# A change to a kernel

A Trainium2 kernel in raw Bass for eight cores. Each change is traced through the code before it is run; then its result is given, and at the end why.

## The inputs

From the reference program:

~~~python
D_MODEL = 1024
BATCH = 1
SEQ = 1024
DEPTH = 1
PLE_DIM = 256
EPS = 1e-6
RG_WIDTH = 512
RG_BLOCKS = 8
RG_BLOCK_DIM = RG_WIDTH // RG_BLOCKS
RG_CONV = 4
RG_C = 8.0
FOX_HEADS = 8
FOX_HEAD_DIM = 64
FOX_WIDTH = FOX_HEADS * FOX_HEAD_DIM
FOX_QBLOCK = 128
FOX_F_BIAS = 3.0
ML_HEADS = 4
ML_HEAD_DIM = 128
ML_WIDTH = ML_HEADS * ML_HEAD_DIM
ML_CHUNK = 128
ML_F_BIAS = 3.0
MIX_WIDTH = RG_WIDTH + FOX_WIDTH + ML_WIDTH
IN_SIZES = (RG_WIDTH, RG_WIDTH,
            FOX_WIDTH, FOX_WIDTH, FOX_WIDTH, FOX_HEADS, FOX_WIDTH,
            ML_WIDTH, ML_WIDTH, ML_WIDTH, ML_HEADS, ML_HEADS, ML_WIDTH, ML_WIDTH)
IN_WIDTH = sum(IN_SIZES)
kernel_name = "hybrid_rglru_fox_mlstm_parallel_heads"
_drawn_inputs = setup_inputs
def setup_inputs(seed: int = 0) -> dict:
    key = jax.random.key(seed)
    ks = jax.random.split(key, 20)
    def nrm(k, shape, scale):
        return scale * jax.random.normal(k, shape, jnp.float32)
    u = jax.random.uniform(ks[10], (DEPTH, RG_WIDTH), jnp.float32, minval=0.9, maxval=0.999)
    a0 = u ** (1.0 / RG_C)
    rg_lambda = jnp.log(a0) - jnp.log1p(-a0)
    return {
        "x": nrm(ks[0], (BATCH, SEQ, D_MODEL), 1.0),
        "p": nrm(ks[1], (DEPTH, BATCH, SEQ, PLE_DIM), 1.0),
        "norm_g": 1.0 + nrm(ks[2], (DEPTH, D_MODEL), 0.02),
        "w_in": nrm(ks[3], (DEPTH, D_MODEL, IN_WIDTH), D_MODEL ** -0.5),
        "rg_conv_w": nrm(ks[4], (DEPTH, RG_CONV, RG_WIDTH), RG_CONV ** -0.5),
        "rg_conv_b": nrm(ks[5], (DEPTH, RG_WIDTH), 0.01),
        "rg_wa": nrm(ks[6], (DEPTH, RG_BLOCKS, RG_BLOCK_DIM, RG_BLOCK_DIM), RG_BLOCK_DIM ** -0.5),
        "rg_ba": nrm(ks[7], (DEPTH, RG_WIDTH), 0.01),
        "rg_wx": nrm(ks[8], (DEPTH, RG_BLOCKS, RG_BLOCK_DIM, RG_BLOCK_DIM), RG_BLOCK_DIM ** -0.5),
        "rg_bx": nrm(ks[9], (DEPTH, RG_WIDTH), 0.01),
        "rg_lambda": rg_lambda,
        "fox_b_f": FOX_F_BIAS + nrm(ks[11], (DEPTH, FOX_HEADS), 0.5),
        "fox_q_g": 1.0 + nrm(ks[12], (DEPTH, FOX_HEAD_DIM), 0.02),
        "fox_k_g": 1.0 + nrm(ks[13], (DEPTH, FOX_HEAD_DIM), 0.02),
        "ml_b_i": nrm(ks[14], (DEPTH, ML_HEADS), 0.5),
        "ml_b_f": ML_F_BIAS + nrm(ks[15], (DEPTH, ML_HEADS), 0.5),
        "w_out": nrm(ks[16], (DEPTH, MIX_WIDTH, D_MODEL), (MIX_WIDTH ** -0.5) * ((2 * DEPTH) ** -0.5)),
        "ple_norm_g": 1.0 + nrm(ks[17], (DEPTH, D_MODEL), 0.02),
        "w_ple_gate": nrm(ks[18], (DEPTH, D_MODEL, D_MODEL), D_MODEL ** -0.5),
        "w_ple": nrm(ks[19], (DEPTH, PLE_DIM, D_MODEL), 0.5 * PLE_DIM ** -0.5),
    }
def setup_inputs(seed=0):
    import zlib
    import numpy as np
    out = dict(_drawn_inputs(seed))
    spreads = {}
    factors = {'rg_conv_b': 4.632,
     'rg_ba': 64.0,
     'rg_bx': 64.0,
     'fox_b_f': 25.064,
     'fox_q_g': 8.0,
     'fox_k_g': 8.0,
     'ml_b_f': 21.477,
     'ple_norm_g': 64.0}
    for name, (base, spread) in spreads.items():
        noise = np.random.default_rng([zlib.crc32(name.encode()), seed]).standard_normal(out[name].shape)
        drawn = base * np.exp(spread * noise) if base else spread * noise
        out[name] = __import__('jax').numpy.asarray(drawn.astype(out[name].dtype))
    for name, factor in factors.items():
        out[name] = (out[name] * factor).astype(out[name].dtype)
    return out
~~~

## The kernel

This version passes the check below. Parts that the changes do not touch are left out, as marked.

~~~python
from contextlib import ExitStack
import concourse.bass as bass
from concourse import mybir
ALU = mybir.AluOpType
ACT = mybir.ActivationFunctionType
AX_X = mybir.AxisListType.X
F32 = mybir.dt.float32
FR = mybir.dt.float32r
CORES = 8
P = 128
S = 1024
D = 1024
KD = D // P
HALF = 512
NB = S // P
OWN = NB - 1
OWN0 = OWN * P
PLE = 256
KP = PLE // P
EPS = 1e-6
KB = 1024
BIG = 1e30
RG_T = 4
RG_C = 8.0
FOX_H, FOX_D = 8, 64
FOX_R = FOX_D + 1
ML_H = 4
CH = 128
CV = CH + 2
NG = 16
ALL_GROUPS = ("fox_v", "rg_x", "ml_a", "ml_b", "fox_k")
OWN_GROUPS = ("ml_q", "fox_q", "ml_o", "ml_gate", "rg_gate", "fox_gate")
RING, OWN_RING = 10, 4
N_MAIN = KD * len(ALL_GROUPS)
TAIL = [("in", 5, k) for k in range(KD)] + [("ple", h, k) for h in range(2) for k in range(KP)]
TAIL += [("w_out", r, h) for r in (8, 9, 10, 11, 0, 1, 2, 3, 4, 5) for h in range(2)]
TAIL += [("w_out", r, h) for h in range(2) for r in (6, 7)]
N_TAIL = len(TAIL)
TAIL += [("w_gate", r, h) for r in range(4, 8) for h in range(2)]
TAIL_LAST = {KD - 1: 1, KD + KP - 1: 2, KD + 2 * KP - 1: 3}
T_GATE = N_MAIN + len(TAIL) - 8
AHEAD = 5
LATE = [("w_gate", r, h) for r in range(4) for h in range(2)]
OWN_STEPS = [("in", g, k) for g in range(5) for k in range(KD)]
O_RG = 4 * KD
BESIDE = [("own", O_RG + j) for j in range(4)] + [("tail", j) for j in range(4)]
BESIDE += [("own", O_RG + 4), ("tail", 4), ("own", O_RG + 5), ("own", O_RG + 6), ("tail", 5), ("own", O_RG + 7), ("tail", 6),
           ("tail", 7)]
BESIDE += [("tail", n) for n in range(KD, N_TAIL)]
N_BESIDE = len(BESIDE) - 4
H_ORDER = [i // 2 + KD // 2 * (i % 2) for i in range(KD)]
OWN_LAST = {KD * g + KD - 1: g + 1 for g in range(5)}
OWN_AT = {
    1: {24 + 4 * i: i for i in range(KD)},
    2: {7 + 3 * i: 8 + i for i in range(KD)},
    3: {},
    4: {**{1 + 3 * i: 16 + i for i in range(KD)}, **{28 + 2 * i: 24 + i for i in range(KD)}},
}
SCORES_AT = (7, 10, 13, 16, 19, 22, 25, 28)
C_NG, C_PG, C_CW, C_CB, C_BA, C_BX, C_LAM, C_QG, C_KG, C_TINY, C_EPS, C_VP = 0, 8, 16, 32, 36, 40, 44, 48, 49, 50, 51, 52
N_PRM = 60
G_BIAS, G_VALID, G_PAD, G_KEEP = 0, 16, 24, 32
N_GC = 96
RD, RA = 12, 14
MD = 8
GD_RAW, GD_LOGS, GD_WEIGHTS, GD_MAXIMA, N_GD = 4, 8, 22, 26, 32
def bc(ap, n):
    return ap.unsqueeze(2).broadcast_to([ap.shape[0], ap.shape[1], n])
def bc1(ap, n):
    return ap.unsqueeze(1).broadcast_to([ap.shape[0], n, ap.shape[1]])
def chunks(group, first=0, end=KD):
    return range(KD * group + first, KD * group + end)
def main_freed(n):
    g, k = divmod(n, KD)
    if n >= N_MAIN:
        i = n - N_MAIN
        return ("last", TAIL_LAST[i]) if i in TAIL_LAST else ("tail", i + 1 - sum(1 for j in TAIL_LAST if j < i))
    if g == 0:
        return ("unit", KD) if k == KD - 1 else ("step", k + 1)
    if g == 1:
        return ("unit", KD + k + 1) if k % 2 else ("step", KD - 1 + k // 2 + 1)
    return ("unit", KD * (g + 1)) if k == KD - 1 else ("step", KD - 1 + RG_T + (KD - 1) * (g - 2) + k + 1)
def own_freed(j):
    if j in OWN_LAST:
        return "unit", OWN_LAST[j]
    return "step", j + 1 - sum(1 for i in OWN_LAST if i < j)
def load_order():
    order = [("main", n) for n in range(KD, RING)] + [("own", j) for j in range(OWN_RING)]
    order += [("main", n + RING) for n in range(KD)]
    for g in range(1, len(ALL_GROUPS)):
        for i in range(NB * KD):
            unit, k = divmod(i, KD)
            if g == 1 and unit % 2 and k in (3, 7):
                order.append(("main", KD + unit - 1 + k // 4 + RING))
            if g > 1 and unit == NB - 1:
                order.append(("main", KD * g + k + RING))
            if i in OWN_AT[g]:
                order.append(("own", OWN_AT[g][i] + OWN_RING))
    for i, (kind, n) in enumerate(BESIDE):
        if i == SCORES_AT[-1]:
            order += [("late", n) for n in range(len(LATE))]
        order.append(("main", N_MAIN + n + RING) if kind == "tail" else ("own", n + OWN_RING))
    order += [("main", N_MAIN + n + RING) for n in range(N_TAIL, len(TAIL))]
    return [(kind, n) for kind, n in order if n < {"main": N_MAIN + len(TAIL), "own": len(OWN_STEPS), "late": len(LATE)}[kind]]
def hybrid(nc, io):
    ctx = ExitStack()
    with ctx:
        BASE = 16512
        top = nc.sbuf_usable_end
        ctx.enter_context(nc.sbuf_tensor("arena", [P, (top - BASE - 96) // 4], F32))
        def at(name, shape, dt, off):
            size = 4
            for n in shape[1:]:
                size *= n
            assert BASE + off + size <= top, (name, off, size)
            return nc.alloc_sbuf_tensor_at(name, shape, dt, offset=BASE + off)
        def sem(name):
            return ctx.enter_context(nc.semaphore(name))
        xh = at("xh", [P, KD, S], FR, 0)
        xl = at("xl", [P, KD, S], FR, 32 * KB)
        o = 64 * KB
        main_h = [at(f"main_h{i}", [P, HALF], FR, o + 4 * KB * i) for i in range(RING)]
        main_l = [at(f"main_l{i}", [P, HALF], FR, o + 4 * KB * i + 2 * KB) for i in range(RING)]
        main_raw = [at(f"main_raw{i}", [P, HALF], F32, o + 4 * KB * i + 2 * KB) for i in range(RING)]
        o += 4 * KB * RING
        own_h = [at(f"own_h{i}", [P, HALF], FR, o + 4 * KB * i) for i in range(OWN_RING)]
        own_l = [at(f"own_l{i}", [P, HALF], FR, o + 4 * KB * i + 2 * KB) for i in range(OWN_RING)]
        own_raw = [at(f"own_raw{i}", [P, HALF], F32, o + 4 * KB * i + 2 * KB) for i in range(OWN_RING)]
        o += 4 * KB * OWN_RING
        RK = o
        xraw = [at(f"xraw{n}", [P, HALF], F32, RK + 2 * KB * n) for n in range(2 * KD)]
        zx = [at(f"zx{c}", [P, S], F32, RK + 4 * KB * c) for c in range(3)]
        xc = [at(f"xc{i}", [P, S], F32, RK + (12 + 4 * i) * KB) for i in range(2)]
        ra = at("ra", [P, S], F32, RK + 20 * KB)
        ri = at("ri", [P, S], F32, RK + 24 * KB)
        wad = at("wad", [P, 2, RG_T, P], F32, RK + 28 * KB)
        keys = at("keys", [FOX_R, FOX_H, S], F32, RK)
# ... lines 138 to 140 left out
        RV = RK + 32 * KB
# ... lines 142 to 147 left out
        RB = RV + 16 * KB
# ... lines 149 to 220 left out
        pS = ctx.enter_context(nc.psum_tensor("pS", [P, 2 * HALF], F32))
        pA0, pA1, pO, pT, pC, pV = [ctx.enter_context(nc.psum_tensor(n, [P, HALF], F32))
                                    for n in ("pA0", "pA1", "pO", "pT", "pC", "pV")]
        pA = [pA0, pA1]
        FOX_K_BANK = [(pA0, pA1, pV)[b % 3] for b in range(NB)]
        V_BANK = [pA0[:, :], pA1[:, :], pO[:, :], pT[:, :], pC[:, :], pV[:, :], pS[:, 0:HALF], pS[:, HALF:]]
# ... lines 227 to 268 left out
        def source(what):
            kind, n = what
            if kind == "main" and n < N_MAIN:
                return io["w_all"][n // KD, (n % KD) * P:(n % KD + 1) * P, :]
            if kind == "own":
                name, a, b = OWN_STEPS[n]
            else:
                name, a, b = TAIL[n - N_MAIN] if kind == "main" else LATE[n]
            if name == "in":
                return io["w_own"][a, b * P:(b + 1) * P, :]
# ... lines 279 to 281 left out
        def slot(what):
            kind, n = what
            if kind == "late":
                return late_h[n], late_l[n]
            return (main_h[n % RING], main_l[n % RING]) if kind == "main" else (own_h[n % OWN_RING], own_l[n % OWN_RING])
        @block.sync
        def _(sp):
            def load(kind, n):
                if kind == "main":
                    if n >= RING:
                        count, value = main_freed(n - RING)
                        sp.wait_ge({"unit": s_mu, "step": s_ms, "last": s_tu, "tail": s_ts}[count], value)
                    sp.dma_start(main_raw[n % RING][:, :], source((kind, n))).then_inc(l_main[n % RING], 16)
                elif kind == "own":
# ... lines 296 to 346 left out
        def _(pe):
            mm = nc.tensor.matmul
            tp = nc.tensor.transpose
            def step(bank, st_h, st_l, mv_h, mv_l, first, last):
                mm(bank, st_h, mv_h, start=first, stop=False)
                mm(bank, st_h, mv_l, start=False, stop=False)
                return mm(bank, st_l, mv_h, start=False, stop=last)
            def half(h):
                return slice(h * HALF, (h + 1) * HALF)
# ... lines 356 to 385 left out
            def beside(i):
                kind, n = BESIDE[i]
                if kind == "own":
                    own(n)
                    return
                pe.wait_ge(s_msp, N_MAIN + n + 1)
                hi, lo = slot(("main", N_MAIN + n))
                name, a, b = TAIL[n]
                if name == "in":
# ... lines 395 to 471 left out
            def gate_columns():
                pe.wait_ge(s_gx, 2)
                for b in range(NB):
                    last = mm(pV[:, 2 * NG * b:2 * NG * (b + 1)], gx[:, b * P:(b + 1) * P], ident[0:96, 0:2 * NG], start=True, stop=True)
                last.then_inc(s_gt, 1)
            def gate_sums():
                pe.wait_ge(s_gd, GD_LOGS)
                logs = gf[:, :, :].rearrange("p c b -> p (c b)")
                mm(pV[:, 0:64], tri, logs[:, 0:64], start=True, stop=False)
                mm(pV[:, 0:64], ones, gi[:, :, :].rearrange("p c b -> p (c b)"), start=False, stop=True)
                mm(pV[:, 64:96], tri, logs[:, 64:96], start=True, stop=True)
                mm(pV[:, 96:128], ones, logs[:, 64:96], start=True, stop=True).then_inc(s_gs, 1)
            def gate_maxima():
                pe.wait_ge(s_gd, GD_WEIGHTS)
                tp(pV[0:96, 128:256], mxw[:, 0:96], ident)
                tp(pV[0:96, 256:384], mxw[:, ML_H:96 + ML_H], ident).then_inc(s_gs, 1)
            def gate_spread():
                pe.wait_ge(s_gd, GD_MAXIMA)
                pe.wait_ge(s_rr, 2)
                mm(pT[:, :], ones[0:ML_H, :], tsp[0:ML_H, :, :].rearrange("p h t -> p (h t)"), start=True, stop=True)
                mm(pV[:, 384:388], ones[0:ML_H, :], msp[0:ML_H, :], start=True, stop=True)
                mm(pV[:, 388:392], peak[0:ML_H, :], ident[0:ML_H, 0:ML_H], start=True, stop=True).then_inc(s_gb, 1)
            def q_transposes(r):
                pe.wait_ge(s_kn, 1)
                pe.wait_ge(*((s_ins, 1) if r == 0 else (s_qs, 1)))
                for i in range(4):
                    last = tp(pT[0:FOX_R, i * P:(i + 1) * P], kn[0][:, 4 * r + i, :], ident)
                last.then_inc(s_qt, 1)
            def four_transposes(src, after, count):
                for wait in after:
                    pe.wait_ge(*wait)
                for i in range(4):
                    last = tp(pT[:, i * P:(i + 1) * P], src[:, i * P:(i + 1) * P], ident)
                last.then_inc(count, 1)
# ... lines 506 to 547 left out
            def own_k_transposes(q, after):
                pe.wait_ge(s_mk, NB * q + 1)
                pe.wait_ge(*after)
                for i in range(2):
                    last = tp(pT[:, i * P:(i + 1) * P], kw[0][:, i, :], ident)
                last.then_inc(s_okt, 1)
            def own_scores(q, after):
                pe.wait_ge(s_kTs, q + 1)
                pe.wait_ge(*after)
                for i in range(2):
                    last = mm(pT[:, i * P:(i + 1) * P], own_kT[:, i, :], ml_qT[:, 2 * q + i, :], start=True, stop=True)
                last.then_inc(s_osc, 1)
            def own_part(q, after):
                pe.wait_ge(s_oe, q + 1)
                pe.wait_ge(s_mv, NB * q + 1)
                pe.wait_ge(*after)
                for i in range(2):
                    last = mm(pT[:, i * CV:(i + 1) * CV], own_kT[:, i, :], vt[0][:, i, :], start=True, stop=True)
                last.then_inc(s_oin, 1)
# ... lines 567 to 581 left out
            def inter(q, after):
                pe.wait_ge(s_mc, q + 1)
                pe.wait_ge(*after)
                for i in range(2):
                    last = mm(pT[:, i * CV:(i + 1) * CV], ml_qT[:, 2 * q + i, :], ml_c[:, i, :], start=True, stop=True)
                last.then_inc(s_ix, 1)
            def ml_y_transposes():
                pe.wait_ge(s_md, 2 * MD)
                for i in range(ML_H):
                    last = tp(pT[:, i * P:(i + 1) * P], ml_n[:, i, 0:CH], ident)
                last.then_inc(s_yt, 1)
            def rg_gate_transposes():
                pe.wait_ge(s_og, 3)
                pe.wait_ge(s_kn, NB + 1)
                for i in range(4):
                    last = tp(pA0[:, i * P:(i + 1) * P], mg_t[:, i * P:(i + 1) * P], ident)
                last.then_inc(s_rgt, 1)
            def fox_y_transposes(r):
                pe.wait_ge(s_fo, 3 * r + 3)
                if r:
                    pe.wait_ge(s_yl, 3)
                for i in (2 * r, 2 * r + 1):
                    last = tp(pV[:, i * P:(i + 1) * P], fox_o[:, i * P:(i + 1) * P], ident)
                last.then_inc(s_yt, 1)
# ... lines 606 to 695 left out
        def _(act):
            af = nc.scalar.activation
            def half(h):
                return slice(h * HALF, (h + 1) * HALF)
            act.dma_start(prm[:, :], io["prm"]).then_inc(l_prm, 16)
            nc.scalar.preload_act_table_set("natural_log_exp_and_others")
            def main_hi(*chunks):
                for n in chunks:
                    i = n % RING
                    act.wait_ge(l_main[i], 16 * (n // RING + 1))
                    af(main_h[i][:, :], main_raw[i][:, :], ACT.Copy).then_inc(s_mh, 1)
            act.wait_ge(l_prm, 16)
            for k in range(KD):
                for h in range(2):
# ... lines 710 to 713 left out
                    if h == 0:
                        main_hi(k)
                if k == 2:
                    af(pre[:, 4:8], prm[:, C_LAM:C_LAM + 4], ACT.Abs).then_inc(s_pe, 1)
# ... lines 718 to 729 left out
            act.wait_ge(s_row, 2)
            main_hi(*range(KD, KD + 5))
            def values(b):
                act.wait_ge(s_mu, b + 1)
                af(vals[:, b, :], V_BANK[b], ACT.Identity, scale=rstd[:, b:b + 1]).then_inc(s_vs, 1)
# ... lines 735 to 741 left out
            def rg_conv(c):
                if c > 1:
                    act.wait_ge(s_rd, RD * (c - 2) + 11)
                for h in range(2):
                    act.wait_ge(s_zx, 2 * c + h + 1)
                    af(xc[c % 2][:, half(h)], zx[c % 3][:, half(h)], ACT.Identity, bias=prm[:, C_CB + c:C_CB + c + 1],
                       scale=prm[:, C_CW + 12 + c:C_CW + 13 + c]).then_inc(s_ci, 1)
            def rg_sigmoids(c):
                for h in range(2):
                    for gate, (to, bias) in enumerate(((ra, C_BA), (ri, C_BX))):
                        act.wait_ge(s_rgp, 4 * c + 2 * h + gate + 1)
                        if c == 0 and h == 0 and gate == 0:
                            act.wait_ge(s_pd, 2)
                        if c and h == 0 and gate == 0:
                            act.wait_ge(s_rd, RD * (c - 1) + 11)
                        af(to[:, half(h)], pS[:, half(gate)], ACT.Tanh, bias=prm[:, bias + c:bias + c + 1], scale=0.5)\
                            .then_inc(s_ra, 1)
            def rg_decays(c):
                if c == 0:
                    act.wait_ge(s_pd, 15)
                for h in range(2):
                    act.wait_ge(s_rd, RD * c + 1 + 2 * h)
                    af(zx[c % 3][:, half(h)], ra[:, half(h)], ACT.Tanh, scale=pre[:, 24 + c:25 + c]).then_inc(s_ra, 1)
                for h in range(2):
                    act.wait_ge(s_ra, RA * c + 5 + h)
                    af(ra[:, half(h)], ra[:, half(h)], ACT.Exp, scale=pre[:, 28 + c:29 + c]).then_inc(s_ra, 1)
            def rg_logs(c):
                nc.scalar.preload_act_table_set("natural_log_exp_and_others")
                for h in range(2):
                    act.wait_ge(s_rd, RD * c + 2 + 2 * h)
                    act.wait_ge(s_ra, RA * c + 5 + h)
                    af(ri[:, half(h)], zx[c % 3][:, half(h)], ACT.Ln, bias=prm[:, C_TINY:C_TINY + 1], scale=2.0)\
                        .then_inc(s_ra, 1)
                    act.wait_ge(s_ra, RA * c + 9 + 2 * h)
                    af(zx[c % 3][:, half(h)], zx[c % 3][:, half(h)], ACT.Ln, bias=cst[:, 3, 0:1]).then_inc(s_ra, 1)
            def rg_roots(c):
                for h in range(2):
                    act.wait_ge(s_rd, RD * c + 6 + h)
                    af(ri[:, half(h)], ri[:, half(h)], ACT.Exp, scale=0.5).then_inc(s_ra, 1)
            rg_conv(0)
            main_hi(*range(KD + 5, KD + 10))
            for h, bank in enumerate((pC, pV)):
                act.wait_ge(s_g, h + 1)
# ... lines 785 to 795 left out
            rg_conv(1)
            rg_roots(0)
            main_hi(*range(KD + 10, KD + 13))
            rg_sigmoids(1)
            rg_decays(1)
            main_hi(KD + 13)
            rg_conv(2)
            main_hi(KD + 14)
            rg_logs(1)
            act.wait_ge(s_gd, N_GD)
            af(w_inter[:, :], wi[:, :], ACT.Exp)
            af(den_floor[:, :], df[:, :], ACT.Exp)
            af(col_w[:, :, :], lw[:, :, 0:OWN], ACT.Exp).then_inc(s_gc, 1)
            act.wait_ge(s_eb, 1)
            for h in range(ML_H):
                af(ml_e[:, h, :], ml_e[:, h, :], ACT.Exp, bias=lw[:, h, OWN:NB], scale=-1.0).then_inc(s_ea, 1)
            main_hi(KD + 15)
            rg_roots(1)
            act.wait_ge(s_ou, 1)
            act.wait_ge(s_gt, 1)
            af(tok[:, :], pO[:, :], ACT.Identity, scale=r_own).then_inc(s_ot, 1)
            def squares(bank, count, value, n):
                act.wait_ge(count, value)
                if n:
                    act.wait_ge(s_kq, 2 * n - 1)
                af(sq[:, :], bank[:, :], ACT.Square).then_inc(s_sq, 1)
            def inverse_roots(n):
                rs = hs[:, 2 * (n % 2) + 1, :]
                act.wait_ge(s_kq, 2 * n + 2)
                if n > 1:
                    act.wait_ge(s_kn, n - 1)
                af(rs, hs[:, 2 * (n % 2), :], ACT.Ln).then_inc(s_kr, 1)
                act.wait_ge(s_kr, 2 * n + 1)
                af(rs, rs, ACT.Exp, scale=-0.5).then_inc(s_kr, 1)
            def gate_parts(done, bank, value, tanh):
                act.wait_ge(*done)
                af(value[:, :], bank[:, :], ACT.Identity, scale=r_own).then_inc(s_ot, 1)
                af(tanh[:, :], bank[:, :], ACT.Tanh, scale=half_r[:, OWN:OWN + 1]).then_inc(s_ot, 1)
            def queries_out(r):
                act.wait_ge(s_qt, r + 1)
                act.wait_ge(s_pd, 15)
                af(qT[0:FOX_R, 4 * r:4 * r + 4, :].rearrange("p h t -> p (h t)"), pT[0:FOX_R, :], ACT.Identity,
                   scale=pre[0:FOX_R, 0:1]).then_inc(s_qs, 1)
            def keys_out(b):
                act.wait_ge(s_kt, 2 * b + 1)
                if b == 0:
                    act.wait_ge(s_rd, RD * RG_T)
                af(keys[:, 0:4, b * P:(b + 1) * P], pS[0:FOX_R, 0:HALF].rearrange("p (h t) -> p h t", t=P), ACT.Copy)\
                    .then_inc(s_ka, 1)
            def ml_values(q, unit):
                act.wait_ge(s_mu, (2 + q) * NB + unit + 1)
                if unit == 2:
                    act.wait_ge(s_oin, q + 1)
                elif unit > 2 or q:
                    act.wait_ge(s_st, OWN * q + unit - 2 if unit > 2 else OWN - 1 + unit)
                else:
                    act.wait_ge(s_vo, 1)
                b = OWN if unit == 0 else unit - 1
                af(vt[unit % 2][:, :, 0:CH], pA[unit % 2][:, 2 * CH:].rearrange("p (h e) -> p h e", e=CH), ACT.Identity,
                   scale=rstd[:, b:b + 1]).then_inc(s_mv, 1)
            def probabilities(h):
                act.wait_ge(s_nm, h + 1)
                act.wait_ge(*((s_pt, 2 * h) if h else (s_kt, 2 * NB)))
                af(probs[:, :], pS[:, :], ACT.Exp, bias=fox_max[:, h:h + 1], accum_out=fox_den[:, h:h + 1])\
                    .then_inc(s_ex, 1)
            def probs_out(h):
                act.wait_ge(s_pt, 2 * h + 2)
                if h:
                    act.wait_ge(s_av, h)
                af(probsT[:, 4:8, :].rearrange("p j t -> p (j t)"), pC[:, :], ACT.Copy).then_inc(s_p1, 1)
            def own_keys_out(q):
                act.wait_ge(s_okt, q + 1)
                af(own_kT[:, :, :].rearrange("p h t -> p (h t)"), pT[:, 0:2 * CH], ACT.Copy).then_inc(s_kTs, 1)
            def own_part_out(q):
                act.wait_ge(s_oin, q + 1)
                af(ml_n[:, 2 * q:2 * q + 2, :].rearrange("p h e -> p (h e)"), pT[:, 0:2 * CV], ACT.Copy).then_inc(s_ins, 1)
            def state_out(q):
                act.wait_ge(s_st, OWN * (q + 1))
                if q:
                    act.wait_ge(s_ix, 1)
                af(ml_c[:, :, :].rearrange("p h e -> p (h e)"), pC[:, 0:2 * CV], ACT.Copy).then_inc(s_mc, 1)
            def y_out(wait, to, bank):
                act.wait_ge(*wait)
                af(to.rearrange("p e t -> p (e t)"), bank, ACT.Copy).then_inc(s_yh, 1)
            act.wait_ge(s_mqt, 1)
            af(ml_qT[:, :, :].rearrange("p h t -> p (h t)"), pT[:, :], ACT.Copy).then_inc(s_tr, 1)
            ml_values(0, 0)
            own_keys_out(0)
            ml_values(0, 1)
            rg_sigmoids(2)
            rg_decays(2)
            own_part_out(0)
            ml_values(0, 2)
            rg_conv(3)
            rg_logs(2)
            rg_roots(2)
            squares(pO, s_ou, 2, 0)
            inverse_roots(0)
            ml_values(0, 3)
            rg_sigmoids(3)
            rg_decays(3)
            ml_values(0, 4)
            queries_out(0)
            rg_logs(3)
            queries_out(1)
            ml_values(0, 5)
            rg_roots(3)
            main_hi(*chunks(3, 0, 2))
            ml_values(0, 6)
            main_hi(*chunks(3, 2, 6))
            ml_values(0, 7)
            main_hi(*chunks(3, 6))
            state_out(0)
            ml_values(1, 0)
            own_keys_out(1)
            ml_values(1, 1)
            own_part_out(1)
            for unit in range(2, NB - 1):
                ml_values(1, unit)
            main_hi(*chunks(4, 0, 6))
            ml_values(1, NB - 1)
            main_hi(*chunks(4, 6))
            state_out(1)
            for b in range(NB):
                if b == NB - 1:
                    main_hi(*range(N_MAIN + 2, N_MAIN + AHEAD))
                if b == 6:
                    act.wait_ge(s_ou, 4)
                    af(mg_t[:, :], pO[:, :], ACT.Tanh, scale=half_r[:, OWN:OWN + 1]).then_inc(s_ot, 1)
                    nc.scalar.preload_act_table_set("natural_log_exp_and_others")
                squares(FOX_K_BANK[b], s_mu, 4 * NB + b + 1, b + 1)
                inverse_roots(b + 1)
                if b:
                    keys_out(b - 1)
                if b == 2:
                    act.wait_ge(s_ou, 3)
                    af(ml_og[:, :], pO[:, :], ACT.Tanh, scale=half_r[:, OWN:OWN + 1]).then_inc(s_ot, 1)
                    nc.scalar.preload_act_table_set("natural_log_exp_and_others")
                if b == 4:
                    act.wait_ge(s_st, 2 * OWN)
                    act.dma_start(pT_raw[:, :, :], io["pT"].rearrange("(k q) t -> q k t", q=P)).then_inc(l_pT, 16)
                if b == 5:
                    act.wait_ge(l_pT, 16)
                    af(pT_h[:, :, :], pT_raw[:, :, :], ACT.Copy).then_inc(s_pTh, 1)
                    main_hi(N_MAIN, N_MAIN + 1)
            def ple_out(h):
                act.wait_ge(s_tu, 2 + h)
                af(ple[h][:, :], pO[:, :], ACT.Copy).then_inc(s_ple, 1)
            for i in range(N_BESIDE):
                if i == 18:
                    ple_out(0)
                if BESIDE[i][0] == "tail":
                    main_hi(N_MAIN + BESIDE[i][1] + AHEAD)
                if i == 3:
                    keys_out(NB - 1)
                if i == 5:
                    y_out((s_yt, 1), yh[2][:, :, :], pT[:, :])
                if i == 14:
                    act.wait_ge(s_og, 2)
                    gate_parts((s_ou, 5), pO, mg_t, fox_o)
                if i == 16:
                    act.wait_ge(s_og, 3)
                    gate_parts((s_tu, 1), pA1, fox_g, fox_o)
                if i == 20:
                    ple_out(1)
                if i == 22:
                    y_out((s_yr, 1), yh[0][:, :, :], y_rg[:, :, :].rearrange("p e t -> p (e t)"))
                if i == 26:
                    for h in range(2):
                        act.dma_start(x_own[h][:, :], io["x"][OWN, :, half(h)]).then_inc(l_xo, 16)
                if i == 30:
                    y_out((s_yt, 2), yh[1][:, 0:2, :], pV[:, 0:2 * P])
                if i == 38:
                    y_out((s_yt, 3), yh[1][:, 2:4, :], pV[:, 2 * P:])
                for h in range(FOX_H):
                    if i == SCORES_AT[h] + 3:
                        probs_out(h)
                    if i == SCORES_AT[h]:
                        probabilities(h)
            def late_hi(*chunks):
                for n in chunks:
                    act.wait_ge(l_late[n], 16)
                    af(late_h[n][:, :], late_raw[n][:, :], ACT.Copy).then_inc(s_lh, 1)
            late_hi(0, 1, 2)
            nc.scalar.preload_act_table_set("natural_log_exp_and_others")
            late_hi(3, 4, 5, 6, 7)
            main_hi(T_GATE + 1)
            for n, k in enumerate(H_ORDER):
                act.wait_ge(s_ht, n % 2 + 1)
                if n > 1:
                    act.wait_ge(s_hl, n - 1)
                if n == 4:
                    act.wait_ge(s_h, 2)
                    af(th[:, :], ht[:, :], ACT.Square, accum_out=fin[:, 0:1]).then_inc(s_hq, 1)
                if n == 2:
                    main_hi(*range(T_GATE + 2, T_GATE + 4))
                if n == 6:
                    main_hi(*range(T_GATE + 4, T_GATE + 5))
                af(hT_h[:, k, :], (pT, pC)[k // 4][:, (k % 4) * P:(k % 4 + 1) * P], ACT.Identity,
                   scale=prm[:, C_PG + k:C_PG + k + 1]).then_inc(s_hh, 1)
            main_hi(*range(T_GATE + 5, T_GATE + KD))
            act.wait_ge(s_hq, 1)
            act.wait_ge(s_hr, 1)
            af(fin[:, 2:3], fin[:, 1:2], ACT.Ln).then_inc(s_hs, 1)
            act.wait_ge(s_hs, 1)
            af(fin[:, 3:4], fin[:, 2:3], ACT.Exp, scale=-0.5).then_inc(s_hs, 1)
            act.wait_ge(s_hs, 2)
            nc.scalar.preload_act_table_set("exp_and_others")
            for h in range(2):
                act.wait_ge(s_gp, h + 1)
                af(th[:, half(h)], pS[:, half(h)], ACT.Tanh, scale=fin[:, 3:4]).then_inc(s_th, 1)
        @block.vector
        def _(dve):
            v = nc.vector
            stt = v.scalar_tensor_tensor
            def half(h):
                return slice(h * HALF, (h + 1) * HALF)
            v.memset(mxw[:, :], 0.0).then_inc(s_mi, 1)
            v.memset(zr[0:ML_H, :], 0.0).then_inc(s_init, 1)
            for i in range(2):
                last = v.memset(vt[i][:, :, CH:], 1.0)
            last.then_inc(s_vo, 1)
            def main_lo(*chunks):
                for n in chunks:
                    i = n % RING
                    dve.wait_ge(s_mh, n + 1)
                    v.tensor_tensor(main_l[i][:, :], main_raw[i][:, :], main_h[i][:, :], ALU.subtract).then_inc(s_msp, 1)
            steps = [0]
            def small(ins):
                steps[0] += 1
                ins.then_inc(s_pd, 1)
                dve.wait_ge(s_pd, steps[0])
            t = [pre[:, 4 * i + 4:4 * i + 8] for i in range(6)]
            dve.wait_ge(l_prm, 16)
            for k in range(KD):
                for h in range(2):
                    n = 2 * k + h
                    dve.wait_ge(s_xh, n + 1)
                    stt(xl[:, k, half(h)], xraw[n][:, :], prm[:, C_NG + k:C_NG + k + 1], xh[:, k, half(h)], ALU.mult,
                        ALU.subtract).then_inc(s_xl, 1)
                    if h == 0:
                        main_lo(k)
                if k == 2:
                    dve.wait_ge(s_pe, 2)
                    small(v.tensor_scalar(t[1], t[0], 1.0, None, ALU.add))
                    small(v.tensor_scalar(prm[:, C_BA:C_BA + 8], prm[:, C_BA:C_BA + 8], 0.5, None, ALU.mult))
                if k == 4:
                    dve.wait_ge(s_pe, 3)
                    small(v.tensor_scalar(t[1], t[1], -1.0, None, ALU.add))
# ... lines 1045 to 1068 left out
            dve.wait_ge(s_cl, 6)
            main_lo(*range(KD, KD + 5))
            def rg_input(u):
                c, h = divmod(u, 2)
                dve.wait_ge(s_mu, NB + u + 1)
                dve.wait_ge(s_rr, h + 1)
                v.tensor_tensor(zx[c % 3][:, half(h)], pA[h][:, :], rstd_row[:, half(h)], ALU.mult).then_inc(s_zx, 1)
            def rg_conv(c, h):
                dve.wait_ge(s_ci, 2 * c + 1 + h)
                for j in range(1, 4):
                    if j > 1:
                        dve.wait_ge(s_cv, 6 * c + 3 * h + j - 1)
                    lo, hi = (j, HALF) if h == 0 else (HALF, S)
                    tap = C_CW + 4 * (3 - j) + c
                    stt(xc[c % 2][:, lo:hi], zx[c % 3][:, lo - j:hi - j], prm[:, tap:tap + 1], xc[c % 2][:, lo:hi],
                        ALU.mult, ALU.add).then_inc(s_cv, 1)
            def rg_gate(c):
                for h in range(2):
                    dve.wait_ge(s_ra, RA * c + 1 + 2 * h)
                    v.tensor_scalar(ra[:, half(h)], ra[:, half(h)], -1.0, 1.0, ALU.max, ALU.add)\
                        .then_inc(s_rd, 1)
                    dve.wait_ge(s_ra, RA * c + 2 + 2 * h)
                    stt(xc[c % 2][:, half(h)], ri[:, half(h)], 1.0, xc[c % 2][:, half(h)], ALU.add, ALU.mult)\
                        .then_inc(s_rd, 1)
            def rg_starts(c):
                dve.wait_ge(s_ra, RA * c + 8)
                starts = ra[:, :].rearrange("p (b t) -> p b t", t=P)[:, :, 0]
                v.tensor_tensor(starts, starts, prm[:, C_VP:C_VP + NB], ALU.mult).then_inc(s_rd, 1)
            def rg_quotients(c):
                for h in range(2):
                    dve.wait_ge(s_ra, RA * c + 10 + 2 * h)
                    v.tensor_tensor(ri[:, half(h)], ri[:, half(h)], zx[c % 3][:, half(h)], ALU.subtract).then_inc(s_rd, 1)
            def rg_scan(c):
                for h in range(2):
                    dve.wait_ge(s_ra, RA * c + 13 + h)
                    x_c = xc[c % 2][:, half(h)]
                    stt(x_c, x_c, 0.5, ri[:, half(h)], ALU.mult, ALU.mult).then_inc(s_rd, 1)
                    dve.wait_ge(s_rd, RD * c + 8 + 2 * h)
                    z = zx[c % 3]
                    v.tensor_tensor_scan(z[:, half(h)], ra[:, half(h)], x_c, z[:, HALF - 1:HALF] if h else 0.0,
                                         ALU.mult, ALU.add).then_inc(s_rd, 1)
                dve.wait_ge(s_rd, RD * c + 11)
                v.tensor_copy(y_rg[:, c, :], zx[c % 3][:, OWN0:]).then_inc(s_rd, 1)
            gd = [0]
            def gate(ins):
                gd[0] += 1
                ins.then_inc(s_gd, 1)
                dve.wait_ge(s_gd, gd[0])
# ... lines 1117 to 1169 left out
            def col_weights():
                dve.wait_ge(s_gc, 1)
                v.tensor_tensor(col_kw[:, :, :], col_w[:, :, :], bc1(rk_scale[:, 0:OWN], ML_H), ALU.mult)
                dve.wait_ge(s_ea, ML_H)
                v.tensor_tensor(ml_e[:, :, :], ml_e[:, :, :], bc1(tri, ML_H), ALU.mult).then_inc(s_ed, 1)
# ... lines 1175 to 1177 left out
            rg_conv(0, 1)
            main_lo(*range(KD + 5, KD + 10))
            gates_raw()
            rg_gate(0)
# ... lines 1182 to 1191 left out
            rg_conv(1, 1)
            main_lo(*range(KD + 10, KD + 13))
            rg_input(5)
            rg_gate(1)
            rg_starts(1)
            gates_exponents()
            main_lo(KD + 13)
            rg_input(6)
            rg_conv(2, 0)
            main_lo(KD + 14)
            rg_quotients(1)
            rg_input(7)
            main_lo(KD + 15)
            rg_scan(1)
            col_weights()
            rg_conv(2, 1)
            def normalise(n, bank, eps):
                ss, rs = hs[:, 2 * (n % 2), :], hs[:, 2 * (n % 2) + 1, :]
                dve.wait_ge(s_sq, n + 1)
                v.tensor_reduce(ss, sq[:, :].rearrange("p (h d) -> p h d", d=FOX_D), AX_X, ALU.add).then_inc(s_kq, 1)
                dve.wait_ge(s_kq, 2 * n + 1)
                v.tensor_scalar(ss, ss, 1.0 / FOX_D, eps, ALU.mult, ALU.add).then_inc(s_kq, 1)
                if n == 0:
                    v.memset(kn[0][:, :, FOX_D:], 1.0)
                else:
                    if n > 1:
                        dve.wait_ge(*((s_qt, 2) if n == 2 else (s_kt, 2 * n - 4)))
                    v.tensor_copy(kn[n % 2][:, :, FOX_D], col_c[:, n - 1, :])
                dve.wait_ge(s_kr, 2 * n + 2)
                v.tensor_tensor(kn[n % 2][:, :, 0:FOX_D], bank[:, :].rearrange("p (h d) -> p h d", d=FOX_D),
                                bc(rs, FOX_D), ALU.mult).then_inc(s_kn, 1)
            def ml_keys(q, unit):
                dve.wait_ge(s_mv, NB * q + unit + 1)
                to, bank = kw[unit % 2], pA[unit % 2]
                if unit == 2:
                    dve.wait_ge(s_okt, q + 1)
                elif unit > 2:
                    dve.wait_ge(s_st, OWN * q + unit - 2)
                elif q:
                    dve.wait_ge(s_st, OWN - 1 + unit)
                if unit == 0:
                    v.tensor_scalar(to[:, :, :].rearrange("p h d -> p (h d)"), bank[:, 0:2 * CH],
                                    rk_scale[:, OWN:OWN + 1], None, ALU.mult).then_inc(s_mk, 1)
                    return
                for i in range(2):
                    w = col_kw[:, 2 * q + i, unit - 1:unit]
                    last = v.tensor_scalar(to[:, i, :], bank[:, i * CH:(i + 1) * CH], w, None, ALU.mult)
                last.then_inc(s_mk, 1)
            def keys_out(b):
                dve.wait_ge(s_kt, 2 * b + 2)
                v.tensor_copy(keys[:, 4:8, b * P:(b + 1) * P], pS[0:FOX_R, HALF:].rearrange("p (h t) -> p h t", t=P))\
                    .then_inc(s_kd, 1)
            def maxima(h):
                m = fox_max[:, h:h + 1]
                dve.wait_ge(s_sc, h + 1)
                v.tensor_reduce(m, pS[:, :], AX_X, ALU.max).then_inc(s_mx, 1)
                dve.wait_ge(s_mx, h + 1)
                v.tensor_scalar(m, m, -1.0, None, ALU.mult).then_inc(s_nm, 1)
            def probs_out(h):
                dve.wait_ge(s_pt, 2 * h + 1)
                if h:
                    dve.wait_ge(s_av, h)
                v.tensor_copy(probsT[:, 0:4, :].rearrange("p j t -> p (j t)"), pT[:, :]).then_inc(s_p0, 1)
            def weight_scores(q):
                dve.wait_ge(s_osc, q + 1)
                dve.wait_ge(s_ed, 1)
                v.tensor_tensor(own_kT[:, :, :], pT[:, 0:2 * P].rearrange("p (h t) -> p h t", t=P),
                                ml_e[:, 2 * q:2 * q + 2, :], ALU.mult).then_inc(s_oe, 1)
            def y_low(n, to, bank, high):
                dve.wait_ge(s_yh, n + 1)
                v.tensor_tensor(to.rearrange("p e t -> p (e t)"), bank, high.rearrange("p e t -> p (e t)"), ALU.subtract)\
                    .then_inc(s_yl, 1)
            def ml_sum(q):
                dve.wait_ge(s_ix, q + 1)
                dve.wait_ge(s_ins, q + 1)
                for i in range(2):
                    hh = 2 * q + i
                    stt(ml_n[:, hh, :], pT[:, i * CV:(i + 1) * CV], w_inter[:, hh:hh + 1], ml_n[:, hh, :], ALU.mult,
                        ALU.add).then_inc(s_md, 1)
            def ml_out(q):
                d = ml_den[:, 2 * q:2 * q + 2]
                n = ml_n[:, 2 * q:2 * q + 2, CH]
                dve.wait_ge(s_md, 4)
                stt(d, n, -1.0, n, ALU.mult, ALU.max).then_inc(s_md, 1)
                dve.wait_ge(s_md, 4 + 6 * q + 1)
                v.tensor_tensor(d, d, den_floor[:, 2 * q:2 * q + 2], ALU.max).then_inc(s_md, 1)
                dve.wait_ge(s_md, 4 + 6 * q + 2)
                v.reciprocal(d, d).then_inc(s_md, 1)
                dve.wait_ge(s_md, 4 + 6 * q + 3)
                v.tensor_scalar(d, d, quarter_r[:, OWN:OWN + 1], None, ALU.mult).then_inc(s_md, 1)
                dve.wait_ge(s_md, 4 + 6 * q + 4)
                dve.wait_ge(s_og, 2)
                for i in range(2):
                    hh = 2 * q + i
                    stt(ml_n[:, hh, 0:CH], ml_n[:, hh, 0:CH], ml_den[:, hh:hh + 1], ml_og[:, hh * CH:(hh + 1) * CH],
                        ALU.mult, ALU.mult).then_inc(s_md, 1)
            ml_keys(0, 0)
            weight_scores(0)
            ml_keys(0, 1)
            rg_gate(2)
            rg_starts(2)
            ml_keys(0, 2)
            rg_conv(3, 0)
            rg_conv(3, 1)
            rg_quotients(2)
            rg_scan(2)
            normalise(0, pO, eps_r[:, OWN:OWN + 1])
            ml_keys(0, 3)
            rg_gate(3)
            rg_starts(3)
            ml_keys(0, 4)
            ml_keys(0, 5)
            rg_quotients(3)
            main_lo(*chunks(3, 0, 2))
            ml_keys(0, 6)
            rg_scan(3)
            main_lo(*chunks(3, 2, 6))
            ml_keys(0, 7)
            main_lo(*chunks(3, 6))
            ml_sum(0)
            ml_keys(1, 0)
            ml_keys(1, 1)
            weight_scores(1)
            for unit in range(2, NB - 1):
                ml_keys(1, unit)
            main_lo(*chunks(4, 0, 6))
            ml_keys(1, NB - 1)
            main_lo(*chunks(4, 6))
            for b in range(NB):
                if b == 6:
                    dve.wait_ge(s_ot, 3)
                    stt(mg_t[:, :], mg_t[:, :], 1.0, pO[:, :], ALU.add, ALU.mult).then_inc(s_og, 1)
                    dve.wait_ge(s_og, 1)
                    stt(ml_og[:, :], ml_og[:, :], 1.0, mg_t[:, :], ALU.add, ALU.mult).then_inc(s_og, 1)
                normalise(b + 1, FOX_K_BANK[b], eps_r[:, b:b + 1])
                if b:
                    keys_out(b - 1)
                if b == 2:
                    ml_sum(1)
                if b == 6:
                    ml_out(0)
                if b == NB - 1:
                    ml_out(1)
                    main_lo(*range(N_MAIN + 2, N_MAIN + AHEAD))
                if b == 6:
                    dve.wait_ge(s_pTh, 1)
                    v.tensor_tensor(pT_l[:, :, :], pT_raw[:, :, :], pT_h[:, :, :], ALU.subtract).then_inc(s_pTl, 1)
                    main_lo(N_MAIN, N_MAIN + 1)
            def fox_out(r):
                heads, cols = slice(4 * r, 4 * r + 4), slice(2 * P * r, 2 * P * r + 2 * P)
                dve.wait_ge(s_ex, 4 * r + 4)
                v.reciprocal(fox_den[:, heads], fox_den[:, heads]).then_inc(s_fo, 1)
                dve.wait_ge(s_fo, 3 * r + 1)
                dve.wait_ge(s_av, 4 * r + 4)
                v.tensor_tensor(fox_o[:, cols].rearrange("p (h d) -> p h d", d=FOX_D), (pV, pO)[r][:, 0:2 * P].rearrange(
                    "p (h d) -> p h d", d=FOX_D), bc(fox_den[:, heads], FOX_D), ALU.mult).then_inc(s_fo, 1)
                dve.wait_ge(s_fo, 3 * r + 2)
                stt(fox_o[:, cols], fox_o[:, cols], 0.5, fox_g[:, cols], ALU.mult, ALU.mult).then_inc(s_fo, 1)
            for i in range(N_BESIDE):
                if BESIDE[i][0] == "tail":
                    main_lo(N_MAIN + BESIDE[i][1] + AHEAD)
                if i == 3:
                    keys_out(NB - 1)
                if i == 6:
                    y_low(0, yl[2][:, :, :], pT[:, :], yh[2][:, :, :])
                if i == 15:
                    dve.wait_ge(s_ot, 5)
                    stt(mg_t[:, :], fox_o[:, :], 1.0, mg_t[:, :], ALU.add, ALU.mult).then_inc(s_og, 1)
                if i == 17:
                    y_flat = y_rg[:, :, :].rearrange("p c t -> p (c t)")
                    dve.wait_ge(s_rgt, 1)
                    stt(y_flat, y_flat, 0.5, pA0[:, :], ALU.mult, ALU.mult).then_inc(s_yr, 1)
                    dve.wait_ge(s_ot, 7)
                    stt(fox_g[:, :], fox_o[:, :], 1.0, fox_g[:, :], ALU.add, ALU.mult).then_inc(s_og, 1)
                if i == 23:
                    y_low(1, yl[0][:, :, :], y_rg[:, :, :].rearrange("p e t -> p (e t)"), yh[0][:, :, :])
                if i == 26:
                    dve.wait_ge(s_og, 4)
                    fox_out(0)
                if i == 31:
                    y_low(2, yl[1][:, 0:2, :], pV[:, 0:2 * P], yh[1][:, 0:2, :])
                if i == 35:
                    fox_out(1)
                if i == 39:
                    y_low(3, yl[1][:, 2:4, :], pV[:, 2 * P:], yh[1][:, 2:4, :])
                for h in range(FOX_H):
                    if i == SCORES_AT[h] + 3:
                        probs_out(h)
                    if i == SCORES_AT[h]:
                        maxima(h)
            dve.wait_ge(l_xo, 32)
            for h in range(2):
                dve.wait_ge(s_wo, h + 1)
                v.tensor_tensor(ht[:, half(h)], pA[h][:, :], x_own[h][:, :], ALU.add).then_inc(s_h, 1)
            main_lo(T_GATE + 1)
            for n, k in enumerate(H_ORDER):
                if n == 2:
                    main_lo(*range(T_GATE + 2, T_GATE + 4))
                if n == 6:
                    dve.wait_ge(s_hq, 1)
                    v.tensor_scalar(fin[:, 1:2], fin[:, 0:1], 4.0 / D, 4.0 * EPS, ALU.mult, ALU.add).then_inc(s_hr, 1)
                    main_lo(*range(T_GATE + 4, T_GATE + 5))
                dve.wait_ge(s_hh, n + 1)
                stt(hT_l[:, k, :], (pT, pC)[k // 4][:, (k % 4) * P:(k % 4 + 1) * P], prm[:, C_PG + k:C_PG + k + 1],
                    hT_h[:, k, :], ALU.mult, ALU.subtract).then_inc(s_hl, 1)
            main_lo(*range(T_GATE + 5, T_GATE + KD))
            dve.wait_ge(s_ple, 2)
            for h in range(2):
                dve.wait_ge(s_th, h + 1)
                stt(th[:, half(h)], th[:, half(h)], 1.0, ple[h][:, :], ALU.add, ALU.mult).then_inc(s_fin, 1)
                dve.wait_ge(s_fin, 2 * h + 1)
                stt(ht[:, half(h)], th[:, half(h)], 0.5, ht[:, half(h)], ALU.mult, ALU.add).then_inc(s_fin, 1)
def build_program(bacc):
    nc = bacc("TRN2", target_bir_lowering=False, num_devices=CORES)
    shapes = {"xT": [D, S], "x": [NB, P, D], "gc": [P, N_GC], "pT": [PLE, P], "prm": [P, N_PRM], "cst": [P, 4, P],
              "wad": [P, 2, RG_T, P], "w_gates": [P, KD, NG], "w_all": [len(ALL_GROUPS), D, HALF],
              "w_own": [len(OWN_GROUPS), D, HALF], "w_out": [12 * P, D], "w_gate": [D, D], "w_ple": [PLE, D]}
    io = {name: nc.dram_tensor(f"in_{name}", shape, F32, kind="ExternalInput").ap() for name, shape in shapes.items()}
    io["out"] = nc.dram_tensor("out", [P, D], F32, kind="ExternalOutput").ap()
    hybrid(nc, io)
    return nc
def kernel(x, p, norm_g, w_in, rg_conv_w, rg_conv_b, rg_wa, rg_ba, rg_wx, rg_bx, rg_lambda, fox_b_f, fox_q_g, fox_k_g,
           ml_b_i, ml_b_f, w_out, ple_norm_g, w_ple_gate, w_ple):
    import numpy as np
    from concourse.bacc import Bacc
    from concourse.bass_utils import run_bass_kernel_spmd
    f32 = np.float32
    put = np.ascontiguousarray
    w = np.asarray(w_in)[0]
    sizes = {"rx": 512, "rg": 512, "fq": 512, "fk": 512, "fv": 512, "ff": 8, "fg": 512, "mq": 512, "mk": 512, "mv": 512,
             "mi": 4, "mf": 4, "mo": 512, "mg": 512}
    begin = dict(zip(sizes, np.cumsum([0] + list(sizes.values()))))
    col = {n: w[:, begin[n]:begin[n] + sizes[n]] for n in sizes}
    pair = [np.concatenate([col["mk"][:, c:c + 256], col["mv"][:, c:c + 256]], axis=1) for c in (0, 256)]
    rx = col["rx"].reshape(2, KD // 2, P, RG_T, P).transpose(3, 0, 2, 1, 4).reshape(D, HALF)
    w_all = put(np.stack([col["fv"], rx, pair[0], pair[1], col["fk"]]))
    w_own = put(np.stack([col[n] for n in ("mq", "fq", "mo", "mg", "rg", "fg")]))
    w_gates = np.concatenate([col["ff"], col["mf"], col["mi"]], axis=1)
    gate_bias = np.concatenate([np.asarray(a)[0] for a in (fox_b_f, ml_b_f, ml_b_i)])
    w_gates = put(w_gates.reshape(KD, P, NG).transpose(1, 0, 2))
    def columns(a):
        return np.asarray(a).reshape(-1, P).T
    def head(a):
        out = np.zeros((P, 1), f32)
        out[:FOX_D, 0] = np.asarray(a)[0]
        return out
    fixed = [columns(norm_g), columns(ple_norm_g), columns(np.asarray(rg_conv_w)[0]), columns(rg_conv_b), columns(rg_ba),
             columns(rg_bx), columns(rg_lambda), head(fox_q_g), head(fox_k_g), np.full((P, 1), 2e-18), np.full((P, 1), EPS, f32)]
    wad = np.zeros((P, 2, RG_T, P), f32)
    for gate, blocks in enumerate((rg_wa, rg_wx)):
        for n in range(8):
            rows = slice(64 * (n % 2), 64 * (n % 2) + 64)
            wad[rows, gate, n // 2, rows] = np.asarray(blocks)[0, n]
    i = np.arange(P)
    cst = np.stack([np.eye(P), np.where(i[None, :] <= i[:, None], 0.0, -BIG), i[:, None] <= i[None, :],
                    np.ones((P, P))], axis=1).astype(f32)
    xs, ps = np.asarray(x)[0], np.asarray(p)[0, 0]
    ins = []
    for c in range(CORES):
# ... lines 1451 to 1455 left out
        before = np.zeros((P, NB), f32)
# ... lines 1457 to 1459 left out
        gc = np.tile(np.concatenate([gate_bias, valid, (valid - 1.0) * BIG, keep.ravel()]).astype(f32), (P, 1))
# ... lines 1461 to 1469 left out
~~~

## The check

Each version is built for the chip and then run in the instruction-level simulator with its race detector on. The run must end, and the outputs must be finite and agree with the reference within bounds. A version can fail by a data race, a semaphore race, a deadlock, NaN or inf, wrong values, a read of memory that it has not written, or a refusal by the build. The simulator fills memory that was never written with NaN and refuses most reads of bytes that still belong to an earlier tile.

## Change 1, to the kernel above

~~~diff
--- before.py
+++ after.py
@@ -39,7 +39,8 @@
 TAIL += [("w_gate", r, h) for r in range(4, 8) for h in range(2)]
 TAIL_LAST = {KD - 1: 1, KD + KP - 1: 2, KD + 2 * KP - 1: 3}
 T_GATE = N_MAIN + len(TAIL) - 8
-AHEAD = 5
+SPLIT_AT = {2: 2, 3: 3, 5: 4, 6: 5, 8: 6, 9: 7}
+SPLIT_AT.update({n + 3: n for n in range(KD, N_TAIL + 1)})
 LATE = [("w_gate", r, h) for r in range(4) for h in range(2)]
 OWN_STEPS = [("in", g, k) for g in range(5) for k in range(KD)]
 O_RG = 4 * KD
@@ -888,12 +889,12 @@
             ml_values(0, 2)
             rg_conv(3)
             rg_logs(2)
+            ml_values(0, 3)
             rg_roots(2)
             squares(pO, s_ou, 2, 0)
-            inverse_roots(0)
-            ml_values(0, 3)
             rg_sigmoids(3)
             rg_decays(3)
+            inverse_roots(0)
             ml_values(0, 4)
             queries_out(0)
             rg_logs(3)
@@ -917,8 +918,6 @@
             main_hi(*chunks(4, 6))
             state_out(1)
             for b in range(NB):
-                if b == NB - 1:
-                    main_hi(*range(N_MAIN + 2, N_MAIN + AHEAD))
                 if b == 6:
                     act.wait_ge(s_ou, 4)
                     af(mg_t[:, :], pO[:, :], ACT.Tanh, scale=half_r[:, OWN:OWN + 1]).then_inc(s_ot, 1)
@@ -944,9 +943,9 @@
             for i in range(N_BESIDE):
                 if i == 18:
                     ple_out(0)
-                if BESIDE[i][0] == "tail":
-                    main_hi(N_MAIN + BESIDE[i][1] + AHEAD)
-                if i == 3:
+                if i in SPLIT_AT:
+                    main_hi(N_MAIN + SPLIT_AT[i])
+                if i == 0:
                     keys_out(NB - 1)
                 if i == 5:
                     y_out((s_yt, 1), yh[2][:, :, :], pT[:, :])
@@ -1294,9 +1293,9 @@
             rg_conv(3, 0)
             rg_conv(3, 1)
             rg_quotients(2)
+            ml_keys(0, 3)
             rg_scan(2)
             normalise(0, pO, eps_r[:, OWN:OWN + 1])
-            ml_keys(0, 3)
             rg_gate(3)
             rg_starts(3)
             ml_keys(0, 4)
@@ -1332,7 +1331,6 @@
                     ml_out(0)
                 if b == NB - 1:
                     ml_out(1)
-                    main_lo(*range(N_MAIN + 2, N_MAIN + AHEAD))
                 if b == 6:
                     dve.wait_ge(s_pTh, 1)
                     v.tensor_tensor(pT_l[:, :, :], pT_raw[:, :, :], pT_h[:, :, :], ALU.subtract).then_inc(s_pTl, 1)
@@ -1348,9 +1346,9 @@
                 dve.wait_ge(s_fo, 3 * r + 2)
                 stt(fox_o[:, cols], fox_o[:, cols], 0.5, fox_g[:, cols], ALU.mult, ALU.mult).then_inc(s_fo, 1)
             for i in range(N_BESIDE):
-                if BESIDE[i][0] == "tail":
-                    main_lo(N_MAIN + BESIDE[i][1] + AHEAD)
-                if i == 3:
+                if i in SPLIT_AT:
+                    main_lo(N_MAIN + SPLIT_AT[i])
+                if i == 0:
                     keys_out(NB - 1)
                 if i == 6:
                     y_low(0, yl[2][:, :, :], pT[:, :], yh[2][:, :, :])
~~~

### Trace

1. The diff, in order.
 - Constants: `AHEAD = 5` goes; `SPLIT_AT` maps a beside index `i` to one tail chunk. Touches the schedule of `main_h`, `main_l`, `s_mh`, `s_msp`.
 - Scalar engine, first stretch: `ml_values(0, 3)` moves ahead of `rg_roots(2)`; `inverse_roots(0)` moves from after `squares(pO, s_ou, 2, 0)` to after `rg_decays(3)`. Touches `pA1`, `vt[1]`, `hs`, `zx`, `ra`, `s_mv`, `s_kr`, `s_ra`.
 - Scalar engine, fox_k loop: the split of tails 2 to 4 at `b == NB - 1` goes.
 - Scalar engine, beside loop: splits follow `SPLIT_AT`; `keys_out(NB - 1)` moves from `i == 3` to `i == 0`. Touches `pS`, `keys`, `s_ka`.
 - Vector engine, first stretch: `ml_keys(0, 3)` moves from after `normalise(0, ...)` to before `rg_scan(2)`. Touches `kw[1]`, `s_mk`.
 - Vector engine, fox_k loop and beside loop: the same split and `keys_out` moves, with `s_kd`.

2. Does `SPLIT_AT` cover each tail once, in order? `TAIL` holds 8 + 4 + 20 + 4 entries before the gate rows, so `N_TAIL` = 36. `BESIDE` has 8 + 8 + 28 = 44 entries, so `N_BESIDE` = 40 and `i` runs 0 to 39. Tails 0 and 1 are split in the fox_k loop. The first dictionary gives tails 2 to 7 at `i` = 2, 3, 5, 6, 8, 9. The update gives n = 8 to 36 at `i` = 11 to 39. Tail 36 is `T_GATE`, and the next call is `main_hi(T_GATE + 1)`. The sequence is 0 to 36 without gap or repeat, so `s_mh` and `s_msp` counts keep their meaning. The coverage closes.

3. Are the splits late enough to stall TensorE? `beside(i)` waits `pe.wait_ge(s_msp, N_MAIN + n + 1)`. Tail 2 is used at `i` = 6 and split at 2; tail 5 is used at 12 and split at 6; tail 8 is used at 16 and split at 11; tail 31 is used at 39 and split at 34. Each split comes earlier in the loop than its use. The slot reload waits belong to the sync queue's `main_freed`, which the diff leaves alone, and tail 13 onward is split at the same `i` as with `AHEAD`.

4. Can `keys_out(NB - 1)` at `i == 0` block? It waits `s_kt` 15 on the scalar engine and 16 on the vector engine. TensorE's call of `k_transposes(7)` is in left-out lines. By then tails 0 and 1 are split, so TensorE can reach `i` = 5 with no further split. Where the call stands cannot be read, so this place stays unsettled and carries little weight.

5. `ml_values(0, 3)` and `ml_keys(0, 3)`. The first waits `s_mu` ≥ 2·8 + 3 + 1 = 20 and `s_st` ≥ 0 + 3 − 2 = 1. The second waits `s_mv` ≥ 4 and `s_st` ≥ 1. On the vector queue it now stands before `rg_scan(2)`, which waits `s_ra` ≥ 14·2 + 13 = 41 from `rg_roots(2)`. On the scalar queue `ml_values(0, 3)` stands before `rg_roots(2)`, and `rg_roots(2)` waits `s_rd` ≥ 12·2 + 6 = 30 from `rg_quotients(2)`, which the vector queue issues before `ml_keys(0, 3)`. Between these two engines there is no loop here. `vt[1]` and `kw[1]` keep their reuse waits on `s_st`. TensorE's part, `state` and `phase`, is left out.

6. Where does `inverse_roots(0)` now stand relative to its users? The scalar queue after the change reads:
 `rg_logs(2)`, `ml_values(0, 3)`, `rg_roots(2)`, `squares(pO, s_ou, 2, 0)`, `rg_sigmoids(3)`, `rg_decays(3)`, `inverse_roots(0)`, `ml_values(0, 4)`.
 The vector queue reads:
 `rg_quotients(2)`, `ml_keys(0, 3)`, `rg_scan(2)`, `normalise(0, pO, ...)`, `rg_gate(3)`, `rg_starts(3)`, `ml_keys(0, 4)`.
 `squares` for n = 0 waits `s_ou` 2 and raises `s_sq` to 1. `normalise(0)` waits `s_sq` 1, raises `s_kq` to 1 and 2, sets the ones column of `kn[0]`, then reaches `dve.wait_ge(s_kr, 2 * n + 2)`, that is `s_kr` ≥ 2. The printed increments of `s_kr` are the two in `inverse_roots`; n = 0 gives the first two. So the vector queue stands there until `inverse_roots(0)` has run.

7. Can the scalar queue reach `inverse_roots(0)`? `rg_sigmoids(3)` waits `s_rgp` ≥ 13 to 16 and `s_rd` ≥ 12·2 + 11 = 35. The writes of `s_rd` per channel are 4 in `rg_gate`, 1 in `rg_starts`, 2 in `rg_quotients`, 4 in the scan halves and 1 in the `y_rg` copy, 12 in all, which agrees with `RD`. After `rg_scan(2)` the count is 36, so 35 is met. Convolution 3 has been issued on the vector queue before `rg_quotients(2)`, so its taps are available to the gate products.
 Next is `rg_decays(3)`, whose first wait for c = 3, h = 0 is `act.wait_ge(s_rd, RD * c + 1 + 2 * h)`, that is `s_rd` ≥ 37. Increment 37 comes from the first `tensor_scalar` of `rg_gate(3)`. That instruction is behind `normalise(0)` on the vector queue.

8. Is there another source for either count? `s_rd` is raised in `rg_gate`, `rg_starts`, `rg_quotients` and `rg_scan`; each such call for channel 3 follows `normalise(0)`. Could the vector engine run `rg_gate(3)` past the standing wait? The Trainium skill's page on PSUM states that ScalarE and VectorE queues are strict FIFO, and `dve.wait_ge` stands in the engine's own stream. So the loop is: vector engine at `s_kr` ≥ 2, held by the scalar engine; scalar engine at `s_rd` ≥ 37 with the count at 36, held by the vector engine. Before the change `inverse_roots(0)` stood ahead of `rg_sigmoids(3)`, which fed `normalise(0)` first.

9. What of table sets, with `Ln` in `inverse_roots(0)` following `Tanh`? No preload stands between them. The Trainium skill's ScalarE page says a compiler pass puts a load before each activation that needs one; the question is moot, since that `Ln` is never reached.

10. Weighing. The split schedule and the paired `ml_values` and `ml_keys` moves close, and the placement of `keys_out` rests on left-out lines. The crossed order of `inverse_roots(0)` after `rg_decays(3)` and `normalise(0)` before `rg_gate(3)` holds on every schedule, and it comes well before the beside loop. No race or wrong value was found ahead of it. The forecast is a hang: both engines wait for ever, with TensorE and the rest stalling behind.

Verdict before the run: it deadlocks (chance of passing: 2 in 100).

### Result

The version deadlocked.

~~~text
DeadlockException: Deadlock detected!
simulate(): machine quiescent with 31 timeline(s) still parked — deadlock:
  core 0 I-1510: parked on SemWait { wait: SyncWait { sync_type: semaphore, id: 229, ant_name: Some("k_normalised"), wait_mode: sem_ge_imm, wait_value: Some(1), wait_reg: None }, receive_overhead_ns: 12 }
  core 0 I-3049: parked on SemWait { wait: SyncWait { sync_type: semaphore, id: 225, ant_name: Some("rg_dve"), wait_mode: sem_ge_imm, wait_value: Some(37), wait_reg: None }, receive_overhead_ns: 8 }
  core 0 I-335: parked on SemWait { wait: SyncWait { sync_type: semaphore, id: 154, ant_name: Some("main_chunk_used"), wait_mode: sem_ge_imm, wait_value: Some(12), wait_reg: None }, receive_overhead_ns: 0 }
  core 0 I-3831: parked on SemWait { wait: SyncWait { sync_type: semaphore, id: 187, ant_name: Some("k_rms"), wait_mode: sem_ge_imm, wait_value: Some(2), wait_reg: None }, receive_overhead_ns: 7 }
[cut]
~~~

## Trying a fix

Steps 6 to 8 found this fault. In the cut message I-3831 waits for `k_rms` 2, the `s_kr` wait of `normalise(0)`, and I-3049 for `rg_dve` 37, the first wait of `rg_decays(3)`. The repair must put `inverse_roots(0)` ahead of channel 3, inside the preloaded `Ln` set.

~~~diff
--- before.py
+++ after.py
@@ -893,7 +893,7 @@
             rg_roots(2)
             squares(pO, s_ou, 2, 0)
+            inverse_roots(0)
             rg_sigmoids(3)
             rg_decays(3)
-            inverse_roots(0)
             ml_values(0, 4)
             queries_out(0)
~~~

With `inverse_roots(0)` directly after `squares`, the vector queue gets `s_kr` 2, finishes `normalise(0)` and reaches `rg_gate(3)`, which gives `s_rd` 37. No count changes, and the earlier `ml_values(0, 3)` and `ml_keys(0, 3)` stay; both were passed in the failing run. The open risk is behind the hang: `keys_out(NB - 1)` at `i == 0` rests on left-out TensorE lines, and the new split schedule has not yet been reached. Both look sound. Chance of passing: 85 in 100.

The patched version passed the check.

The run confirms that the wait cycle is cured and that the split schedule and paired moves pass in the simulator; the patched version was not run on a chip. The patch gives up the later place of `inverse_roots(0)`. "ahead of channel 3, inside the preloaded `Ln` set" is too strict: between `rg_sigmoids(3)` and `rg_decays(3)`, or with `normalise(0)` after `rg_starts(3)`, this cycle also opens, and the set plays no part in it.

## Why change 1 failed

The rule comes from the code: each engine meets its waits in its own program order, and the Trainium skill's PSUM page adds that ScalarE and VectorE queues are strict FIFO. Before the change, `inverse_roots(0)` stood directly after `squares`, so the vector queue could leave `normalise(0)` before the scalar queue waited for `rg_gate(3)`. On a chip the same waits could never be met, so it would hang too; not run there.

The trace in hindsight. Steps 6 to 8 decided it and hold. The recount of `SPLIT_AT` in step 2 holds too: 44 entries in `BESIDE`, `N_BESIDE` 40, tails 2 to 36 once each. Steps 4 and 5 rested in part on left-out TensorE lines, and the failing run stopped before the beside loop, so it did not settle step 4. The patched version keeps the split schedule and the earlier `keys_out(NB - 1)` and passed, which settles both for the simulator.

To carry over. When a call is moved down one engine's queue past a call that waits on a second engine, check whether the second engine's instruction that raises that count sits behind a wait for the moved call's own increments, directly or through the waits of other engines.
